# A change to a kernel

A Trainium2 kernel in Tile. Each change is traced through the code before it is run; then its result is given, and at the end why.

## The inputs

From the reference program:

~~~python
D_MODEL = 1024
BATCH = 1
SEQ = 256
DEPTH = 2
EPS = 1e-6
MLA_HEADS = 8
MLA_Q_LORA = 256
MLA_KV_LORA = 128
MLA_NOPE = 128
MLA_ROPE = 64
MLA_V = 128
MLA_QK = MLA_NOPE + MLA_ROPE
MLA_IN = MLA_Q_LORA + MLA_KV_LORA + MLA_ROPE
ROPE_THETA = 10000.0
Q_BLOCK = 128
MLSTM_HEADS = 8
MLSTM_V = D_MODEL // MLSTM_HEADS
MLSTM_QK = MLSTM_V // 2
MLSTM_QK_TOT = MLSTM_HEADS * MLSTM_QK
MLSTM_V_TOT = MLSTM_HEADS * MLSTM_V
MLSTM_IN = 2 * MLSTM_QK_TOT + MLSTM_V_TOT + D_MODEL + 2 * MLSTM_HEADS
MLSTM_CHUNK = 64
CONV_W = 4
GATE_CAP = 15.0
D_FF = 7 * D_MODEL // 2
N_EXPERTS = 8
TOP_K = 2
N_EVEN = (DEPTH + 1) // 2
N_ODD = DEPTH // 2
kernel_name = 'hybrid_mla_mlstm_moe_trunk'
~~~

The reference program's inputs, by name, type and shape:

~~~text
x: float32 [1, 256, 1024]
positions: int32 [1, 256]
norm_mix: float32 [2, 1024]
norm_ffn: float32 [2, 1024]
final_norm: float32 [1024]
mla_w_in: float32 [1, 1024, 448]
mla_q_norm: float32 [1, 256]
mla_w_qb: float32 [1, 256, 1536]
mla_kv_norm: float32 [1, 128]
mla_w_kvb: float32 [1, 128, 2048]
mla_w_out: float32 [1, 1024, 1024]
mlstm_w_in: float32 [1, 1024, 3088]
mlstm_conv_w: float32 [1, 4, 1024]
mlstm_conv_b: float32 [1, 1024]
mlstm_gate_b: float32 [1, 16]
mlstm_head_norm: float32 [1, 1024]
mlstm_w_out: float32 [1, 1024, 1024]
ffn_w_gate: float32 [1, 1024, 3584]
ffn_w_up: float32 [1, 1024, 3584]
ffn_w_down: float32 [1, 3584, 1024]
moe_router: float32 [1, 1024, 8]
moe_w_gate: float32 [1, 8, 1024, 3584]
moe_w_up: float32 [1, 8, 1024, 3584]
moe_w_down: float32 [1, 8, 3584, 1024]
~~~

## The kernel

This version passes the check below. Parts that the changes do not touch are left out, as marked.

~~~python
from contextlib import ExitStack
from functools import partial
import numpy as np
import concourse.bass as bass
import concourse.tile as tile
from concourse import mybir
from concourse.masks import make_identity
from concourse._compat import with_exitstack
F32 = mybir.dt.float32
F32R = mybir.dt.float32r
BF16 = mybir.dt.bfloat16
I32 = mybir.dt.int32
AF = mybir.ActivationFunctionType
OP = mybir.AluOpType
AX = mybir.AxisListType
P = 128
S = 256
NT = S // P
D = 1024
KB = D // P
EPS = 1e-6
HEADS = 8
Q_LORA, KV_LORA, NOPE, ROPE, VD = 256, 128, 128, 64, 128
QK = NOPE + ROPE
MLA_IN = Q_LORA + KV_LORA + ROPE
DFF = 3584
NCH = DFF // 512
NE = 8
MASKED = -1e30
SHIFT = 1000.0
TWO_PI = 6.283185307179586
NB_RAW = 9
NB_HI = 4
NB_LO = 4
AHEAD = 3
WARM1 = 8
WARM2 = 2
FIRST = 2
SECOND = 3
T_LAG = 2
START0 = 5
START1 = 1
# ... lines 43 to 45 left out
EARLY = (4, 0, 0), (4, 0, 1), (0, 0, 0), (0, 0, 1)
def _parts_of_two_pi():
    parts, rest = [], TWO_PI
    for bits in (8, 8, 8):
        m, e = np.frexp(rest)
        piece = float(np.ldexp(np.floor(m * 2**bits), e - bits))
        parts.append(piece)
        rest -= piece
    parts.append(float(np.float32(rest)))
    return parts
@with_exitstack
def trunk(ctx: ExitStack, tc: tile.TileContext, out, rope_inv, x, positions, norm_mix, norm_ffn,
          final_norm, mla_w_in, mla_q_norm, mla_w_qb, mla_kv_norm, mla_w_kvb, mla_w_out, mlstm_w_in,
          mlstm_conv_w, mlstm_conv_b, mlstm_gate_b, mlstm_head_norm, mlstm_w_out, ffn_w_gate,
          ffn_w_up, ffn_w_down, moe_router, moe_w_gate, moe_w_up, moe_w_down):
    nc = tc.nc
    one = ctx.enter_context(tc.tile_pool(name="one", bufs=1))
    weights = ctx.enter_context(tc.tile_pool(name="weights", bufs=1))
    big = ctx.enter_context(tc.tile_pool(name="big", bufs=1))
    work = ctx.enter_context(tc.tile_pool(name="work", bufs=2))
    psum = ctx.enter_context(tc.tile_pool(name="psum", bufs=1, space=bass.MemoryType.PSUM))
    count = [0]
    def uniq(name):
        count[0] += 1
        return f"{name}_{count[0]}"
    def const(shape, dtype, name):
        return one.tile(shape, dtype, name=name, tag=name)
    def bigt(shape, dtype, name):
        return big.tile(shape, dtype, name=uniq(name), tag="big", bufs=6)
    SHARED = {"lat": "hid", "qr": "act", "rope_u": "ye_hi", "rope_v": "ye_lo", "pr": "act", "pT": "hid",
              "conv": "hid", "qks": "act", "y": "hid",
              "pack0": "hT_hi", "pack1": "hT_lo", "pack2": "ye_hi", "pos_i": "oh", "pos_f": "oh", "ang": "ohT", "turns": "ohT",
              "rows": "hT_hi", "rb": "oh", "g_rows": "oh", "nM": "ye_hi", "gr": "ohT", "Mr": "ohT"}
    def tmp(shape, dtype, name):
        tag = SHARED.get(name, name)
        return work.tile(shape, dtype, name=uniq(name), tag=tag, bufs={"act": 3, "junk": 1}.get(tag, 2))
    def ps(tag, shape, dtype=F32):
        return psum.tile(shape, dtype, name=uniq("ps_" + tag), tag=tag, bufs=4)
    def load(src, shape, key=None):
        if key in early:
            return early.pop(key)
        n = int(np.prod(shape[1:]))
        t = weights.tile([P, 2048], F32, name=uniq("raw"), tag="raw", bufs=NB_RAW)
        v = t[:, :n]
        if len(shape) == 3:
            v = v.rearrange("p (k c) -> p k c", k=shape[1])
        nc.sync.dma_start(v, src)
        return v
    early = {}
    held = []
    def load_early(src, key):
        early[key] = bigt([P] + list(src.shape[1:]), F32, "early")
        nc.gpsimd.dma_start(early[key], src)
    class Stream:
        def __init__(self):
            self.items, self.ready, self.later, self.at = [], [], [], 0
        def piece(self, src, shape, use, after=None, key=None):
            raw = []
            def get(j):
                if not raw:
                    raw.append(load(src, shape, key))
                v = raw[0]
                return split(v[:, 2 * j:2 * j + 2] if shape[1] == 4 else v[:, j])
            self.items.append((lambda: get(0), lambda w: use(0, w), None))
            self.items.append((lambda: get(1), lambda w: use(1, w), after))
        def fill(self, upto):
            while len(self.ready) < upto and self.at + len(self.ready) < len(self.items):
                self.ready.append(self.items[self.at + len(self.ready)][0]())
        def soon(self, n, f):
            self.later.append([n, f])
        def run(self):
            while self.at < len(self.items):
                self.fill(AHEAD + 1)
                _, use, after = self.items[self.at]
                use(self.ready.pop(0))
                self.at += 1
                for entry in list(self.later):
# ... lines 123 to 128 left out
    def split(v, sub=nc.vector):
        shape = list(v.shape)
        n = int(np.prod(shape[1:]))
        hi = weights.tile([P, 1024], F32R, name=uniq("whi"), tag="whi", bufs=NB_HI)[:, :n]
        lo = weights.tile([P, 1024], F32R, name=uniq("wlo"), tag="wlo", bufs=NB_LO)[:, :n]
        if len(shape) == 3:
            hi = hi.rearrange("p (k c) -> p k c", k=shape[1])
            lo = lo.rearrange("p (k c) -> p k c", k=shape[1])
        with ExitStack() as order:
            if held:
                for ins in held.pop(0):
                    order.enter_context(tc.issue_after(ins))
            nc.scalar.copy(hi, v)
            if sub:
                sub.tensor_sub(lo, v, hi.bitcast(F32))
        return hi, lo
    def mm3(o, l, r, start, stop):
        nc.tensor.matmul(o, l[0], r[0], start=start, stop=False)
        nc.tensor.matmul(o, l[0], r[1], start=False, stop=False)
        nc.tensor.matmul(o, l[1], r[0], start=False, stop=stop)
    def cols(w):
        return w.rearrange("(k p) c -> p k c", p=P)
    ident = const([P, P], F32, "ident")
    make_identity(nc, ident)
    xs = const([P, NT, D], F32, "xs")
    xv = x.rearrange("o (b p) d -> p (o b) d", p=P)
    nc.sync.dma_start(xs[:, 0], xv[:, 0])
    nc.sync.dma_start(xs[:, 1], xv[:, 1])
    PACKS = [("pack0", [(norm_mix[0:1].rearrange("l (b p) -> (l b) p", p=P), 8)]),
# ... lines 158 to 163 left out
    NCOL = 83
    COL_MIX0, COL_Q, COL_KV, COL_FFN, COL_MIX1, COL_CW, COL_CB, COL_HN = 0, 8, 10, 11, 27, 35, 67, 75
    packs = []
    def load_pack(i, queue):
        name, parts = PACKS[i]
        n = sum(rows for _, rows in parts)
        pack = tmp([n, P], F32, name)
        at_row = 0
        for src, rows in parts:
            queue.dma_start(pack[at_row:at_row + rows], src)
            at_row += rows
        packs.append((pack, n))
    load_pack(0, nc.scalar)
    pos_i = tmp([NT, P], I32, "pos_i")
    nc.gpsimd.dma_start(pos_i, positions.rearrange("o (b p) -> (o b) p", p=P))
    inv = const([P, ROPE // 2], F32, "inv")
    nc.scalar.dma_start(inv, rope_inv.to_broadcast([P, ROPE // 2]))
    raw_in = [load(cols(mla_w_in[0])[:, 4 * i:4 * i + 4], [P, 4, MLA_IN]) for i in range(2)]
    load_pack(1, nc.sync)
    raw_qb = [load(cols(mla_w_qb[0])[:, k], [P, HEADS * QK]) for k in range(2)]
    raw_kvb = load(mla_w_kvb[0], [P, HEADS * (NOPE + VD)])
    load_pack(2, nc.sync)
    gate_b = const([P, 2 * HEADS], F32, "gate_b")
    nc.gpsimd.dma_start(gate_b, mlstm_gate_b.to_broadcast([P, 2 * HEADS]))
    raw_g = const([P, KB, 2 * HEADS], F32, "raw_g")
    nc.sync.dma_start(raw_g, cols(mlstm_w_in[0])[:, :, 3072:3088])
    wr = const([P, KB, NE], F32, "wr")
    nc.sync.dma_start(wr, cols(moe_router[0]))
    filler = const([P, 512], BF16, "filler")
    nc.vector.memset(filler, 1.0)
    def keep_warm(n):
        p = ps("b", [P, 512])
        for _ in range(n):
            nc.tensor.matmul(p, filler[:, :P], filler, start=True, stop=True)
    keep_warm(START0)
    identb = const([P, P], BF16, "identb")
    nc.gpsimd.tensor_copy(identb, ident)
    maskq = const([P, 3, P], BF16, "maskq")
    masks = const([P, 3, P], BF16, "masks")
    for m, sign in ((maskq, 1), (masks, -1)):
        nc.gpsimd.memset(m, 0.0)
        for b in (0, 2):
            nc.gpsimd.affine_select(out=m[:, b], in_=m[:, b], compare_op=OP.is_ge, fill=MASKED, base=0,
                                    pattern=[[-sign, P]], channel_multiplier=sign)
    upto = const([P, P], F32, "upto")
# ... lines 209 to 213 left out
    beforeb = const([P, P], BF16, "beforeb")
# ... lines 215 to 217 left out
    onesb = const([P, P], BF16, "onesb")
    nc.gpsimd.memset(onesb, 1.0)
    slots = const([P, S], F32, "slots")
    nc.gpsimd.iota(slots, pattern=[[1, S]], base=-int(SHIFT), channel_multiplier=0,
                   allow_small_or_imprecise_dtypes=True)
    earlier = const([P, NE, NE], F32, "earlier")
# ... lines 224 to 226 left out
    R = 32 + HEADS
# ... lines 228 to 233 left out
    col = const([P, NCOL], F32, "col")
    def to_columns(i, c0):
        pack, n = packs[i]
        p = ps("b", [P, n])
        nc.tensor.transpose(p, pack, ident[:n, :n])
        nc.vector.tensor_copy(col[:, c0:c0 + n], p)
    def gain(i):
        return col[:, i:i + 1]
# ... lines 242 to 254 left out
        for _ in range(3):
# ... lines 256 to 265 left out
    def rsqrt(ssq, scales, name):
        y, steps = rsqrt_steps(ssq, scales, name)
        for step in steps:
            step()
        return y
    def square_sum(src, acc):
        junk = tmp([P, 1024], BF16, "junk")[:, :int(np.prod(src.shape[1:]))]
        nc.scalar.activation(junk, src, AF.Square, accum_out=acc)
    class Turned:
        def __init__(self, gain0):
            self.gain0, self.p = gain0, {}
        def turn(self, b, h):
            for k in range(4 * h, 4 * h + 4):
                if b == 0 and k % 2 == 0:
                    self.p[k // 2] = ps("a", [P, 2, S])
                nc.tensor.transpose(self.p[k // 2][:, k % 2, b * P:(b + 1) * P], xs[:, b, k * P:(k + 1) * P], ident)
        def parts(self, h):
            if h == 0:
                self.pair = bigt([P, KB, S], F32R, "xT_hi"), bigt([P, KB, S], F32R, "xT_lo")
            for k in (4 * h, 4 * h + 2, 4 * h + 1, 4 * h + 3):
                last = gain_split(self.pair[0][:, k:k + 1], self.pair[1][:, k:k + 1], self.p[k // 2][:, k % 2:k % 2 + 1],
                           self.gain0 + k)
            held[:] = [[(), last], [(), held[-1] if held else (), last, last]][h]
        def done(self, b, h):
            if h == 1:
                for bb in range(NT):
                    self.turn(bb, b)
                self.parts(b)
            if (b, h) == (1, 1):
                self.ssq = tmp([P, NT], F32, "turned_s")
                for bb in range(NT):
                    square_sum(xs[:, bb], self.ssq[:, bb:bb + 1])
        def rsqrt(self, name):
            return rsqrt(self.ssq, [(0, NT, D)], name)
    def gain_split(hi, lo, t, i):
        n = t.shape[1]
        for j in range(n):
            first = nc.scalar.activation(hi[:, j], t[:, j], AF.Copy, scale=gain(i + j))
            second = nc.vector.scalar_tensor_tensor(lo[:, j], t[:, j], gain(i + j), hi[:, j].bitcast(F32),
                                                    op0=OP.mult, op1=OP.subtract)
        return first.ins, second.ins
    def tok(pair, k, b):
        return pair[0][:, k, b * P:(b + 1) * P], pair[1][:, k, b * P:(b + 1) * P]
    def at(pair, *idx):
        return pair[0][idx], pair[1][idx]
    def add_to_x(p, b, h):
        nc.vector.tensor_add(xs[:, b, h * 512:(h + 1) * 512], p, xs[:, b, h * 512:(h + 1) * 512])
    def in_order():
        return tc.manual_schedule(engines={nc.tensor.engine, nc.vector.engine, nc.scalar.engine})
    class Out:
        def __init__(self, w, done=None):
            self.w, self.done = w, done
            self.acc = {(b, h): ps("b", [P, 512]) for b in range(NT) for h in range(2)}
        def rows(self, i, pair, then=None):
            raw = load(cols(self.w)[:, 2 * i:2 * i + 2], [P, 2, D])
            wps = [split(raw[:, kk]) for kk in range(2)]
            if then:
                then()
            final = i == KB // 2 - 1
            order = [(kk, h, b) for kk in range(2) for h in range(2) for b in range(NT)]
            if final:
                order.sort(key=lambda o: o[1:])
            for kk, h, b in order:
                mm3(self.acc[b, h], tok(pair, kk, b), at(wps[kk], slice(None), slice(h * 512, h * 512 + 512)),
                    i + kk == 0, final and kk == 1)
                if final and kk == 1:
                    add_to_x(self.acc[b, h], b, h)
                    if self.done:
                        self.done(b, h)
    def rope_steps(dst, src, cb, sb, n, on=nc.vector):
        H = ROPE // 2
        cb = cb[:, None, :].to_broadcast([P, n, H])
        sb = sb[:, None, :].to_broadcast([P, n, H])
        steps = []
        for half, cu, cv, op in ((slice(0, H), cb, sb, on.tensor_sub), (slice(H, ROPE), sb, cb, on.tensor_add)):
            u = tmp([P, HEADS, H], F32, "rope_u")[:, :n]
            v = tmp([P, HEADS, H], F32, "rope_v")[:, :n]
            steps += [partial(on.tensor_mul, u, src[:, :, :H], cu),
                      partial(on.tensor_mul, v, src[:, :, H:], cv),
                      partial(op, dst[:, :, half], u, v)]
        return steps
    def rope(*args):
        for f in rope_steps(*args):
            f()
# ... lines 350 to 374 left out
    for part in _parts_of_two_pi():
# ... lines 376 to 380 left out
    def step(n=1):
        for _ in range(min(n, len(steps))):
            steps.pop(0)()
    aT = bigt([P, KB, S], F32R, "xT_hi"), bigt([P, KB, S], F32R, "xT_lo")
    def x_block(k):
        gain_split(aT[0][:, k:k + 1], aT[1][:, k:k + 1], x_p[k // 2][:, k % 2:k % 2 + 1], COL_MIX0 + k)
        step(2)
# ... lines 388 to 390 left out
    def in_split(i, sub=nc.vector):
        w = split(raw_in[i // 2][:, 2 * (i % 2):2 * (i % 2) + 2], sub)
        step(2)
        return w
    def in_products(i, w, b):
        for l, r in ((0, 0), (1, 0), (0, 1)):
            for kk in range(2):
                k = 2 * i + kk
                nc.tensor.matmul(proj[b][:, :MLA_IN], aT[l][:, k, b * P:(b + 1) * P], w[r][:, kk],
                                 start=k + l + r == 0, stop=k == KB - 1 and r == 1)
    def q_split(k, half, sub=nc.vector):
        return split(raw_qb[k][:, half * 4 * QK:(half + 1) * 4 * QK], sub)
    QSUB = nc.gpsimd, nc.gpsimd
# ... lines 404 to 426 left out
    def lat_squares(b):
        square_sum(proj[b][:, :Q_LORA], ssq[:, b:b + 1])
        square_sum(proj[b][:, Q_LORA:Q_LORA + KV_LORA], ssq[:, NT + b:NT + b + 1])
# ... lines 430 to 458 left out
    def lat_block(k):
        gain_split(cT_hi[:, k:k + 1], cT_lo[:, k:k + 1], lat_p[k % 2][:, k // 2:k // 2 + 1], COL_Q + k)
# ... lines 461 to 467 left out
    def q_rotary(wq4, b):
        p = ps("a", [P, 4, ROPE])
        for k in range(2):
            mm3(p, tok(cT, k, b), at(wq4[k], slice(None), slice(None), slice(NOPE, QK)), k == 0, k == 1)
        return p
    def by_head(wq):
        return [tuple(w.rearrange("p (h c) -> p h c", h=4) for w in wk) for wk in wq]
    qr_first = [q_rotary(by_head(wq_first), b) for b in range(NT)]
    rows = tmp([P, 2, S], F32, "rows")
# ... lines 477 to 490 left out
    def rotary_key():
        kr_p = ps("b", [P, S])
        for b in range(NT):
            kr = tmp([P, 2, ROPE], F32, "kr")
            cx = tmp([P, 2, ROPE // 2], F32, "cx")
            for i, table in enumerate((cos, sin)):
                nc.vector.tensor_scalar(cx[:, i], table[:, b], rx[:, b:b + 1], None, op0=OP.mult)
            rope(kr, lats[b][:, 384:].rearrange("p (n c) -> p n c", n=2), cx[:, 0], cx[:, 1], 2)
            nc.tensor.transpose(kr_p[:, b * P:(b + 1) * P], kr, ident)
        nc.scalar.copy(krT[:ROPE, 0], kr_p[:ROPE])
        nc.scalar.copy(krT[ROPE:, 1], kr_p[ROPE:])
    vt = bigt([P, NT, D], F32, "vt")
    probs, outs = [], []
    def attend(h, pr, q, k):
# ... lines 505 to 519 left out
        for b in range(NT):
            blk = slice(b, 2 * b + 1)
            nc.vector.tensor_scalar(pr[:, blk], pr[:, blk], sm[:, b:b + 1], None, op0=OP.mult)
    def heads_out(h2):
        o = ps("a", [P, 2, S])
        for j in range(2):
# ... lines 526 to 538 left out
    for half in range(2):
# ... lines 540 to 570 left out
        for b in range(NT):
            t = ps("a", [P, 2, P])
            for j in range(2):
                nc.tensor.transpose(t[:, j], qrs[b][:, 2 * j:2 * j + 2], ident)
            nc.scalar.copy(qrT[:, 2 * half:2 * half + 2, b * P:(b + 1) * P], t)
        pr4 = bigt([P, 4, 3, P], F32, "pr")
        for h in range(hs, hs + 4):
            if half and h % 2 == 0:
                outs.append(heads_out(h // 2 - 2))
            probs.append(pr4[:, h - hs])
            attend(h, probs[h], qT[:, h - hs], kT[:, h - hs])
    x_ffn = Turned(COL_FFN)
    out_mla = Out(mla_w_out[0], x_ffn.done)
    for h2 in range(HEADS // 2):
        if h2 >= 2:
            outs.append(heads_out(h2))
        if h2:
            out_mla.rows(h2 - 1, outs[h2 - 1])
    with in_order():
        out_mla.rows(HEADS // 2 - 1, outs[-1])
    class Chunk:
        def __init__(self, aT, r, nb, wg, wu, wd, c, down, before):
            self.nb, self.wd, self.c, self.down = nb, wd, c, down
            self.hid = []
            act = []
            for which, w in enumerate((wg, wu)):
                p = [ps("a", [P, 512]) for _ in range(nb)]
                for i in range(2):
                    raw = load(cols(w)[:, 4 * i:4 * i + 4, c * 512:(c + 1) * 512], [P, 4, 512])
                    for k2 in range(2):
                        wp = split(raw[:, 2 * k2:2 * k2 + 2])
                        for b in range(nb):
                            for kk in range(2):
                                k = 4 * i + 2 * k2 + kk
                                mm3(p[b], tok(aT, k, b), at(wp, slice(None), kk), k == 0, k == KB - 1)
                for b in range(nb):
                    if which == 0:
                        a = tmp([P, 512], F32, "act")
                        nc.scalar.activation(a, p[b], AF.Silu, scale=r[:, b:b + 1])
                        act.append(a)
                    else:
                        hid = tmp([P, 512], F32, "hid")
                        nc.vector.scalar_tensor_tensor(hid, p[b], r[:, b:b + 1], act[b], op0=OP.mult, op1=OP.mult)
                        self.hid.append(hid)
                if which == 0 and before:
                    before.transposed()
        def transposed(self, tags=("hT_hi", "hT_lo")):
            self.parts = parts = []
            for b in range(self.nb):
                t = ps("a", [P, 4, P])
                for j in range(4):
                    nc.tensor.transpose(t[:, j], self.hid[b][:, j * P:(j + 1) * P], ident)
                hi = tmp([P, 4, P], F32R, tags[0])
                lo = tmp([P, 4, P], F32R, tags[1])
                nc.scalar.copy(hi, t)
                nc.vector.tensor_sub(lo, t, hi.bitcast(F32))
                parts.append((hi, lo))
        def finish(self, i):
            k = 4 * self.c + 2 * i
            raw = load(cols(self.wd)[:, k:k + 2], [P, 2, D])
            self.down(self.c, i, self.parts, [split(raw[:, kk]) for kk in range(2)])
# ... lines 632 to 635 left out
    def dense_down(c, i, parts, wps):
# ... lines 637 to 640 left out
        for kk, h, b in order:
            first = c == 0 and i + kk == 0
            if first:
                acc_ffn[b, h] = ps("b", [P, 512])
            mm3(acc_ffn[b, h], at(parts[b], slice(None), 2 * i + kk),
                at(wps[kk], slice(None), slice(h * 512, h * 512 + 512)), first, final and kk == 1)
            if final and kk == 1:
                add_to_x(acc_ffn[b, h], b, h)
                x_mix.done(b, h)
    last = None
    for c in range(NCH):
        ch = Chunk(aT, r, NT, ffn_w_gate[0], ffn_w_up[0], ffn_w_down[0], c, dense_down, last)
        if last:
            last.finish(0)
            if c == NCH - 1:
                ch.transposed(("ye_hi", "ye_lo"))
            last.finish(1)
        last = ch
    last.finish(0)
    with in_order():
        last.finish(1)
    aT = x_mix.pair
    w1 = mlstm_w_in[0]
    wg = weights.tile([P, KB, 2, 2 * HEADS], F32R, name=uniq("whi"), tag="whi", bufs=NB_HI)
    nc.scalar.copy(wg[:, :, 0], raw_g)
    nc.vector.tensor_sub(wg[:, :, 1], raw_g, wg[:, :, 0].bitcast(F32))
    qk = bigt([P, KB, S], F32, "qk")
    def by_channel(piece):
        p2 = [ps("a", [P, 2, S]) for _ in range(2)]
        for i in range(2):
            raw = load(cols(w1)[:, 4 * i:4 * i + 4, piece * 512:(piece + 1) * 512], [P, 4, 512])
            for k2 in range(2):
                wp = split(raw[:, 2 * k2:2 * k2 + 2])
                for j in range(4):
                    for kk in range(2):
                        k = 4 * i + 2 * k2 + kk
                        mm3(p2[j // 2][:, j % 2], at(wp, slice(None), kk, slice(j * P, (j + 1) * P)),
                            at(aT, slice(None), k), k == 0 and j % 2 == 0, k == KB - 1 and j % 2 == 1)
        return p2
    def convolved(c, p):
        src = tmp([P, S], F32, "qks")
        nc.vector.tensor_mul(src, p, rb)
        cv = tmp([P, S], F32, "conv")
        nc.scalar.activation(cv, src, AF.Identity, scale=gain(COL_CW + 3 * 8 + c), bias=gain(COL_CB + c))
        on = nc.vector
        for d in range(1, 4):
            on.scalar_tensor_tensor(cv[:, d:], src[:, :S - d], gain(COL_CW + (3 - d) * 8 + c), cv[:, d:],
                                    op0=OP.mult, op1=OP.add)
        nc.scalar.activation(qk[:, c], cv, AF.Silu)
    pq = by_channel(0)
    rx = x_mix.rsqrt("mix1")
    rb_p = ps("b", [P, S])
    for b in range(NT):
        nc.tensor.matmul(rb_p[:, b * P:(b + 1) * P], rx[:, b:b + 1].to_broadcast([P, P]), ident, start=True, stop=True)
    rb = tmp([P, S], F32, "rb")
    nc.scalar.copy(rb, rb_p)
    G = 2 * HEADS
    rows_p = ps("b", [2 * G, S])
    for k in range(KB):
        for n in range(2):
            nc.tensor.matmul(rows_p, wg[:, k].rearrange("p a c -> p (a c)"), aT[n][:, k],
                             start=k + n == 0, stop=k == KB - 1 and n == 1)
    g_rows = tmp([2 * G, S], F32, "g_rows")
    nc.vector.tensor_copy(g_rows, rows_p)
    gl = const([P, NT, G], F32, "gl")
    gates_p = ps("b", [P, NT, 2, G])
# ... lines 707 to 740 left out
    for b in range(NT):
        nc.tensor.transpose(Mp[:, b], Mr[:HEADS, b * P:(b + 1) * P], ident[:HEADS, :HEADS])
    floor = const([P, NT, HEADS], F32, "floor")
    nc.vector.tensor_sub(floor, nF, Mp)
# ... lines 745 to 747 left out
    def by_token(c0):
        pv = [ps("a", [P, 512]) for _ in range(NT)]
        for i in range(2):
            raw = load(cols(w1)[:, 4 * i:4 * i + 4, c0:c0 + 512], [P, 4, 512])
            for k2 in range(2):
                wp = split(raw[:, 2 * k2:2 * k2 + 2])
                for b in range(NT):
                    for kk in range(2):
                        k = 4 * i + 2 * k2 + kk
                        mm3(pv[b], tok(aT, k, b), at(wp, slice(None), kk), k == 0, k == KB - 1)
        return pv
    vx = bigt([P, NT, HEADS, VD + 1], F32, "vx")
    nc.gpsimd.memset(vx[:, :, :, VD:], 1.0)
    for piece in range(2):
        pv = by_token(1024 + piece * 512)
        if piece == 0:
            for c in range(4):
                convolved(4 + c, pq[c // 2][:, c % 2])
        else:
            nc.scalar.activation(floor, floor, AF.Exp)
        for b in range(NT):
            nc.scalar.activation(vx[:, b, 4 * piece:4 * piece + 4, :VD], pv[b].rearrange("p (h c) -> p h c", h=4),
                                 AF.Copy, scale=rx[:, b:b + 1])
    wts = [bigt([P, 4, 3, P], F32, "wts") for _ in range(2)]
    for h in range(HEADS):
        e = ps("b", [P, 3, P])
        ef = e.rearrange("p a c -> p (a c)")
        nc.tensor.matmul(ef, identb, masks.rearrange("p a c -> p (a c)"), start=True, stop=False)
        nc.tensor.matmul(ef, pick[:, h:h + 1].to_broadcast([R, P]), nM.rearrange("p a c -> p (a c)"),
                         start=False, stop=True)
        ex = tmp([P, 3, P], F32, "pr")
# ... lines 779 to 781 left out
        part = slice((h % 2) * 64, (h % 2) * 64 + 64)
# ... lines 783 to 789 left out
    for h in range(HEADS):
# ... lines 791 to 796 left out
        nc.vector.scalar_tensor_tensor(dh, n[:, :, VD], -1.0, floor[:, :, h], op0=OP.mult, op1=OP.max)
        nc.vector.tensor_tensor(dh, n[:, :, VD], dh, op=OP.max)
        for b in range(NT):
            square_sum(n[:, b, :VD], hsq[:, 2 * h + b:2 * h + b + 1])
        hm.append(wt[:, 0:2])
        nc.vector.tensor_copy(hm[h], n[:, :, :VD])
    nc.vector.reciprocal(den, den)
# ... lines 804 to 806 left out
    nc.vector.tensor_mul(r, r, den)
    og = bigt([P, NT, D], F32, "og")
    for piece in range(2):
        pv = by_token(2048 + piece * 512)
        for b in range(NT):
            nc.scalar.activation(og[:, b, piece * 512:(piece + 1) * 512], pv[b], AF.Sigmoid, scale=rx[:, b:b + 1])
    for e, c, i in EARLY[:3]:
        load_early(cols(moe_w_down[0, e])[:, 4 * c + 2 * i:4 * c + 2 * i + 2], (e, c, i))
    xT = {}
    x_gain = bigt([P, NT, D], F32, "x_gain")
    ssq_h = const([P, 2, NT], F32, "ssq_h")
    lg = const([P, NT, NE], F32, "lg")
    lg_p = []
    gt = const([P, NT, NE, NE], F32, "gt")
    eq = const([P, NT, NE, NE], F32, "eq")
    rank = const([P, NT, NE], F32, "rank")
    sel = const([P, NT, NE], BF16, "sel")
    slot = const([P, NT, NE], F32, "slot")
    gains = []
    for h in range(2):
        gains.append(tmp([P, 512], F32, ("ye_hi", "ye_lo")[h]))
        nc.gpsimd.dma_start(gains[h], norm_ffn[1:2, h * 512:(h + 1) * 512].to_broadcast([P, 512]))
    def times_gain(b, h):
        part = slice(h * 512, (h + 1) * 512)
        nc.vector.tensor_mul(x_gain[:, b, part], xs[:, b, part], gains[h])
    def square(b, h):
        square_sum(xs[:, b, h * 512:(h + 1) * 512], ssq_h[:, h, b:b + 1])
    def transposed(b, h):
        t = ps("a", [P, 4, P])
        for j in range(4):
            nc.tensor.transpose(t[:, j], xs[:, b, (4 * h + j) * P:(4 * h + j + 1) * P], ident)
        xT[b, h] = tmp([P, 4, P], F32, "hid" if b and h else "act")
        nc.scalar.copy(xT[b, h], t)
    def logits(b, h):
        if not h:
            lg_p.append(ps("a", [P, NE]))
        for j in range(4):
            k = 4 * h + j
            nc.tensor.matmul(lg_p[b], xT[b, h][:, j], wr[:, k], start=k == 0, stop=k == KB - 1)
    def compare(b):
        full = [P, NE, NE]
        other = lg[:, b][:, None, :].to_broadcast(full)
        mine = lg[:, b][:, :, None].to_broadcast(full)
        nc.vector.tensor_copy(lg[:, b], lg_p[b])
        nc.vector.tensor_tensor(gt[:, b], other, mine, op=OP.is_gt)
        nc.vector.tensor_tensor(eq[:, b], other, mine, op=OP.is_equal)
        nc.vector.tensor_mul(eq[:, b], eq[:, b], earlier)
    def to_router(b, h):
        if h == 0:
            square(b, h)
            times_gain(b, h)
        elif b == 0:
            transposed(0, 0)
            transposed(1, 0)
            square(0, 1)
        else:
            transposed(0, 1)
            logits(0, 0)
            transposed(1, 1)
            logits(1, 0)
            logits(0, 1)
            times_gain(0, 1)
            times_gain(1, 1)
            square(1, 1)
            logits(1, 1)
    nc.vector.tensor_mul(wr, wr, col[:, COL_FFN + KB:COL_FFN + 2 * KB][:, :, None].to_broadcast([P, KB, NE]))
    out_mlstm = Out(mlstm_w_out[0], to_router)
    before = None
    for h2 in range(HEADS // 2):
        t = ps("a", [P, 2, S])
        y = tmp([P, 2, NT, VD], F32, "y")
        for j in range(2):
            h = 2 * h2 + j
            for b in range(NT):
                nc.vector.scalar_tensor_tensor(y[:, j, b], hm[h][:, b], r[:, 2 * h + b:2 * h + b + 1],
                                               og[:, b, h * VD:(h + 1) * VD], op0=OP.mult, op1=OP.mult)
                nc.tensor.transpose(t[:, j, b * P:(b + 1) * P], y[:, j, b], ident)
        hi = tmp([P, 2, S], F32R, "hT_hi")
        lo = tmp([P, 2, S], F32R, "hT_lo")
        gain_split(hi, lo, t, COL_HN + 2 * h2)
        if before:
            out_mlstm.rows(h2 - 1, before)
        before = hi, lo
    tokens, act, hid, hT, acc, frow = {}, {}, {}, {}, {}, []
    def expert_chunk(e, c):
        chunk = slice(c * 512, (c + 1) * 512)
        for w, after in ((moe_w_gate, gated), (moe_w_up, upped)):
            p = []
            for i in range(2):
                moe.piece(cols(w[0, e])[:, 4 * i:4 * i + 4, chunk], [P, 4, 512], partial(inner, e, i, p),
                          partial(after, e, c, p) if i else None)
    def inner(e, i, p, j, w):
        if i + j == 0:
            p.append(ps("a", [P, 512]))
        xg = tokens[e][0]
        for kk in range(2):
            k = 4 * i + 2 * j + kk
            mm3(p[0], (xg[:, 0, k], xg[:, 1, k]), at(w, slice(None), kk), k == 0, k == KB - 1)
    def gated(e, c, p):
        act[e, c] = tmp([P, 512], F32, "act")
        nc.scalar.activation(act[e, c], p[0], AF.Silu, scale=tokens[e][2])
        if c == 3 and e + 1 < NE:
# ... lines 909 to 919 left out
        def transposed():
            t = ps("a", [P, 4, P])
            for j in range(4):
                nc.tensor.transpose(t[:, j], h[:, j * P:(j + 1) * P], ident)
            hi = tmp([P, 4, P], F32R, "hT_hi")
            lo = tmp([P, 4, P], F32R, "hT_lo")
            nc.scalar.copy(hi, t)
            nc.vector.tensor_sub(lo, t, hi.bitcast(F32))
            hT[e, c] = hi, lo
        moe.soon(T_LAG, transposed)
    def expert_down(e, c):
        for i in range(2):
            moe.piece(cols(moe_w_down[0, e])[:, 4 * c + 2 * i:4 * c + 2 * i + 2], [P, 2, D], partial(outer, e, c, i),
                      partial(summed, e) if i and c == NCH - 1 else None, (e, c, i))
    def outer(e, c, i, j, w):
        k = 2 * i + j
        for h in range(2):
            if c + k == 0:
                acc[h] = ps("b", [P, 512])
            mm3(acc[h], at(hT[e, c], slice(None), k), at(w, slice(None), slice(h * 512, h * 512 + 512)),
                c + k == 0, c == NCH - 1 and k == 3)
# ... lines 941 to 956 left out
    def scatter(e, h, b, ye):
        ohT = tokens[e][1]
        p = ps("b", [P, 512])
        for n, part in enumerate(ye):
            nc.tensor.matmul(p, ohT[:, b * P:(b + 1) * P], part, start=n == 0, stop=n == 1)
        xo = xs[:, b, h * 512:(h + 1) * 512]
        nc.vector.scalar_tensor_tensor(xo, p, cw[:, b, e:e + 1], xo, op0=OP.mult, op1=OP.add)
    moe = Stream()
    for e in range(NE):
        for c in range(NCH):
            expert_chunk(e, c)
            if e + c:
                expert_down(*((e, c - 1) if c else (e - 1, NCH - 1)))
    expert_down(NE - 1, NCH - 1)
    for e, c, i in EARLY[3:]:
        load_early(cols(moe_w_down[0, e])[:, 4 * c + 2 * i:4 * c + 2 * i + 2], (e, c, i))
    region = ExitStack()
    region.enter_context(in_order())
    out_mlstm.rows(HEADS // 2 - 1, before, partial(moe.fill, FIRST))
    keep_warm(WARM1)
    for b in range(NT):
        compare(b)
    nc.vector.tensor_add(gt, gt, eq)
    nc.vector.tensor_reduce(rank, gt, axis=AX.X, op=OP.add)
    nc.vector.tensor_scalar(sel, rank, 2.0, None, op0=OP.is_lt)
    pp = ps("a", [P, 3, NE])
    nc.tensor.matmul(pp[:, 0], beforeb, sel[:, 0], start=True, stop=True)
    nc.tensor.matmul(pp[:, 1], onesb, sel[:, 0], start=True, stop=False)
    nc.tensor.matmul(pp[:, 1], beforeb, sel[:, 1], start=False, stop=True)
    nc.tensor.matmul(pp[:, 2], onesb, sel[:, 0], start=True, stop=False)
    nc.tensor.matmul(pp[:, 2], onesb, sel[:, 1], start=False, stop=True)
    keep_warm(WARM2)
    nc.vector.scalar_tensor_tensor(slot, sel, -SHIFT, pp[:, 0:2], op0=OP.mult, op1=OP.add)
    is1 = const([P, NT, NE], F32, "is1")
    is2 = const([P, NT, NE], F32, "is2")
    top = const([P, 2, NT], F32, "top")
    tt = const([P, NT, NE], F32, "tt")
    cw = const([P, NT, NE], F32, "cw")
    most = const([P, 1], F32, "most")
    over = const([1, 1], I32, "over")
    def two_best():
        nc.vector.tensor_scalar(is2, rank, 1.0, None, op0=OP.is_equal)
        nc.vector.tensor_reduce(top[:, 0], lg, axis=AX.X, op=OP.max)
        nc.vector.tensor_mul(tt, lg, is2)
        nc.vector.tensor_reduce(most, pp[:, 2], axis=AX.X, op=OP.max)
        nc.vector.tensor_reduce(top[:, 1], tt, axis=AX.X, op=OP.add)
    def their_weights():
        nc.vector.tensor_sub(top[:, 1], top[:, 1], top[:, 0])
        nc.vector.tensor_scalar(is1, rank, 0.0, None, op0=OP.is_equal)
        nc.vector.tensor_scalar(over, most[0:1], float(P), None, op0=OP.is_gt)
        nc.vector.tensor_mul(top[:, 1], top[:, 1], r)
        nc.scalar.activation(top[:, 0], top[:, 1], AF.Sigmoid, scale=-1.0)
        nc.scalar.activation(top[:, 1], top[:, 1], AF.Sigmoid)
    def combine_weights():
        for b in range(NT):
            nc.vector.tensor_scalar(cw[:, b], is1[:, b], top[:, 0, b:b + 1], None, op0=OP.mult)
        for b in range(NT):
            nc.vector.scalar_tensor_tensor(cw[:, b], is2[:, b], top[:, 1, b:b + 1], cw[:, b], op0=OP.mult, op1=OP.add)
    def one_hot(e, base):
        oh = tmp([P, NT, P], F32, "oh")
        for b in range(NT):
            nc.vector.tensor_scalar(oh[:, b], slots[:, base:base + P], slot[:, b, e:e + 1], None, op0=OP.is_equal)
        return oh
    def by_slot(oh, dtype):
        ohT = tmp([P, S], dtype, "ohT")
        t = ps("a", [P, S])
        for b in range(NT):
            nc.tensor.transpose(t[:, b * P:(b + 1) * P], oh[:, b], ident)
        nc.scalar.copy(ohT, t)
        return ohT
    def scales(oh):
        p = ps("a", [P, 1])
        for b in range(NT):
            nc.tensor.matmul(p, oh[:, b], r[:, b:b + 1], start=b == 0, stop=b == NT - 1)
        scale = tmp([P, 1], F32, "scale")
        nc.vector.tensor_copy(scale, p)
        return scale
    def gathered(oh, k4):
        t = ps("a", [P, 4, P])
        for b in range(NT):
            for j in range(4):
                k = 4 * k4 + j
                nc.tensor.matmul(t[:, j], x_gain[:, b, k * P:(k + 1) * P], oh[:, b],
                                 start=b + j == 0, stop=b == NT - 1 and j == 3)
        return t
    def gather(oh, pair, k4):
        t = gathered(oh, k4)
        hi, lo = pair[:, 0, 4 * k4:4 * k4 + 4], pair[:, 1, 4 * k4:4 * k4 + 4]
        nc.scalar.copy(hi, t)
        nc.vector.tensor_sub(lo, t, hi.bitcast(F32))
    oh = one_hot(0, 0)
    ssq = tmp([P, NT], F32, "moe_s")
    nc.vector.tensor_add(ssq, ssq_h[:, 0], ssq_h[:, 1])
    r = rsqrt(ssq, [(0, NT, D)], "moe")
    moe.fill(SECOND)
    pair = bigt([P, 2, KB, P], F32R, "xg")
    for k4 in range(2):
        gather(oh, pair, k4)
    tokens[0] = pair, by_slot(oh, F32R), scales(oh)
    moe.soon(1, two_best)
    moe.soon(2, their_weights)
# ... lines 1058 to 1060 left out
    rv = nc.values_load(over[0:1, 0:1], min_val=0, max_val=1)
    xg = bigt([P, KB, P], F32, "xg")
    with tc.If(rv > 0):
        for e in range(NE):
# ... lines 1065 to 1103 left out
    halves = [slice(0, 512), slice(512, 1024)]
    xg = bigt([P, NT, D], F32, "xg")
    for b in range(NT):
        ssq = tmp([P, 2], F32, "fin_s")
        for h, part in enumerate(halves):
            square_sum(xs[:, b, part], ssq[:, h:h + 1])
            nc.gpsimd.tensor_mul(xg[:, b, part], xs[:, b, part], frow[0][:, part])
        both = tmp([P, 1], F32, "fin_b")
        nc.vector.tensor_add(both, ssq[:, 0:1], ssq[:, 1:2])
        r = rsqrt(both, [(0, 1, D)], "fin")
        nc.scalar.activation(xg[:, b, halves[0]], xg[:, b, halves[0]], AF.Copy, scale=r)
        nc.vector.tensor_scalar(xg[:, b, halves[1]], xg[:, b, halves[1]], r, None, op0=OP.mult)
        for part in halves:
            nc.sync.dma_start(ov[:, b, part], xg[:, b, part])
_INS = ["x", "positions", "norm_mix", "norm_ffn", "final_norm", "mla_w_in", "mla_q_norm", "mla_w_qb",
        "mla_kv_norm", "mla_w_kvb", "mla_w_out", "mlstm_w_in", "mlstm_conv_w", "mlstm_conv_b",
        "mlstm_gate_b", "mlstm_head_norm", "mlstm_w_out", "ffn_w_gate", "ffn_w_up", "ffn_w_down",
        "moe_router", "moe_w_gate", "moe_w_up", "moe_w_down"]
def kernel(**inputs):
    import concourse.bacc as bacc
    from concourse.bass_utils import run_bass_kernel_spmd as run
    nc = bacc.Bacc("TRN2", target_bir_lowering=False, num_devices=1)
    power = (10000.0 ** (np.arange(0, ROPE, 2) / ROPE)).astype(np.float32)
    inv = (np.float32(1.0) / power)[None, :]
    arrays = {"rope_inv_dram": np.ascontiguousarray(inv)}
    args = {"rope_inv": nc.dram_tensor("rope_inv_dram", inv.shape, F32, kind="ExternalInput").ap()}
    for name in _INS:
        a = np.ascontiguousarray(inputs[name])
        arrays[f"{name}_dram"] = a
        args[name] = nc.dram_tensor(f"{name}_dram", a.shape, mybir.dt.from_np(a.dtype), kind="ExternalInput").ap()
    args["out"] = nc.dram_tensor("out_dram", (1, S, D), F32, kind="ExternalOutput").ap()
    with tile.TileContext(nc) as tc:
        trunk(tc, **args)
    r = run(nc, [arrays], core_ids=[0])
    return r.results[0]["out_dram"]
~~~

## The check

Each version is built for the chip and then run in the instruction-level simulator with its race detector on. The run must end, and the outputs must be finite and agree with the reference within bounds. A version can fail by a data race, a semaphore race, a deadlock, NaN or inf, wrong values, a read of memory that it has not written, or a refusal by the build. The simulator fills memory that was never written with NaN and refuses most reads of bytes that still belong to an earlier tile. Tile gives a tile its slot at its first write; tiles of one tag take their slots in the order in which the code first writes them, while other ready work may be reordered; a deadlock over slots is found when the kernel is built.

## Change 1, to the kernel above

~~~diff
--- before.py
+++ after.py
@@ -33,7 +33,9 @@
 NB_HI = 4
 NB_LO = 4
 AHEAD = 3
-WARM1 = 8
+WARM1 = 0
+PER = 1
+POOL = 0
 WARM2 = 2
 FIRST = 2
 SECOND = 3
@@ -57,7 +59,7 @@
 def trunk(ctx: ExitStack, tc: tile.TileContext, out, rope_inv, x, positions, norm_mix, norm_ffn,
           final_norm, mla_w_in, mla_q_norm, mla_w_qb, mla_kv_norm, mla_w_kvb, mla_w_out, mlstm_w_in,
           mlstm_conv_w, mlstm_conv_b, mlstm_gate_b, mlstm_head_norm, mlstm_w_out, ffn_w_gate,
-          ffn_w_up, ffn_w_down, moe_router, moe_w_gate, moe_w_up, moe_w_down):
+          ffn_w_up, ffn_w_down, moe_w_gate, moe_w_up, moe_w_down, router_rows):
     nc = tc.nc
     one = ctx.enter_context(tc.tile_pool(name="one", bufs=1))
     weights = ctx.enter_context(tc.tile_pool(name="weights", bufs=1))
@@ -93,6 +95,7 @@
         return v
     early = {}
     held = []
+    chores = []
     def load_early(src, key):
         early[key] = bigt([P] + list(src.shape[1:]), F32, "early")
         nc.gpsimd.dma_start(early[key], src)
@@ -134,6 +137,9 @@
         if len(shape) == 3:
             hi = hi.rearrange("p (k c) -> p k c", k=shape[1])
             lo = lo.rearrange("p (k c) -> p k c", k=shape[1])
+        for _ in range(PER):
+            if chores:
+                chores.pop(0)()
         with ExitStack() as order:
             if held:
                 for ins in held.pop(0):
@@ -187,8 +193,6 @@
     nc.gpsimd.dma_start(gate_b, mlstm_gate_b.to_broadcast([P, 2 * HEADS]))
     raw_g = const([P, KB, 2 * HEADS], F32, "raw_g")
     nc.sync.dma_start(raw_g, cols(mlstm_w_in[0])[:, :, 3072:3088])
-    wr = const([P, KB, NE], F32, "wr")
-    nc.sync.dma_start(wr, cols(moe_router[0]))
     filler = const([P, 512], BF16, "filler")
     nc.vector.memset(filler, 1.0)
     def keep_warm(n):
@@ -588,6 +592,32 @@
             out_mla.rows(h2 - 1, outs[h2 - 1])
     with in_order():
         out_mla.rows(HEADS // 2 - 1, outs[-1])
+    ffn_gain = []
+    for h in range(2):
+        ffn_gain.append(tmp([P, 512], F32, ("ye_hi", "ye_lo")[h]))
+        nc.gpsimd.dma_start(ffn_gain[h], norm_ffn[1:2, h * 512:(h + 1) * 512].to_broadcast([P, 512]))
+    def router_pair(g):
+        t = bigt([P, 2, D], F32, "wr")
+        nc.gpsimd.dma_start(t, router_rows[None, 2 * g:2 * g + 2].to_broadcast([P, 2, D]))
+        return t
+    def times_ffn_gain(t, h):
+        part = slice(h * 512, (h + 1) * 512)
+        nc.gpsimd.tensor_mul(t[:, :, part], t[:, :, part], ffn_gain[h][:, None, :].to_broadcast([P, 2, 512]))
+    def dot(acc, a, b):
+        junk = tmp([P, 1024], BF16, "junk")
+        nc.vector.tensor_tensor_reduce(junk, a, b, 1.0, 0.0, OP.mult, OP.add, acc)
+    wr = [router_pair(g) for g in range(NE // 2)]
+    for t in wr:
+        for h in range(2):
+            times_ffn_gain(t, h)
+    wo_wr = const([P, KB, NE], F32, "wo_wr")
+    x_wr = const([P, NT, NE], F32, "x_wr")
+    w_out_piece = {}
+    def out_dot(k, e):
+        if k % 2 == 0 and e == 0:
+            w_out_piece[0] = load(cols(mlstm_w_out[0])[:, k:k + 2], [P, 2, D])
+        dot(wo_wr[:, k, e:e + 1], w_out_piece[0][:, k % 2], wr[e // 2][:, e % 2])
+    chores += [partial(out_dot, k, e) for k in range(KB) for e in range(NE)]
     class Chunk:
         def __init__(self, aT, r, nb, wg, wu, wd, c, down, before):
             self.nb, self.wd, self.c, self.down = nb, wd, c, down
@@ -659,6 +689,8 @@
     last.finish(0)
     with in_order():
         last.finish(1)
+    while chores:
+        chores.pop(0)()
     aT = x_mix.pair
     w1 = mlstm_w_in[0]
     wg = weights.tile([P, KB, 2, 2 * HEADS], F32R, name=uniq("whi"), tag="whi", bufs=NB_HI)
@@ -687,6 +719,16 @@
             on.scalar_tensor_tensor(cv[:, d:], src[:, :S - d], gain(COL_CW + (3 - d) * 8 + c), cv[:, d:],
                                     op0=OP.mult, op1=OP.add)
         nc.scalar.activation(qk[:, c], cv, AF.Silu)
+    def x_dot(b, e):
+        dot(x_wr[:, b, e:e + 1], xs[:, b], wr[e // 2][:, e % 2])
+    def again(g):
+        wr[g] = router_pair(g)
+        for h in range(2):
+            times_ffn_gain(wr[g], h)
+    chores += [partial(x_dot, b, e) for e in range(4) for b in range(NT)]
+    chores[4:4] = [partial(again, 2)]
+    chores += [partial(again, 3)]
+    chores += [partial(x_dot, b, e) for e in range(4, 8) for b in range(NT)]
     pq = by_channel(0)
     rx = x_mix.rsqrt("mix1")
     rb_p = ps("b", [P, S])
@@ -756,6 +798,11 @@
                         k = 4 * i + 2 * k2 + kk
                         mm3(pv[b], tok(aT, k, b), at(wp, slice(None), kk), k == 0, k == KB - 1)
         return pv
+    while chores:
+        chores.pop(0)()
+    wo_pair = const([P, KB, 2, NE], F32R, "wo_pair")
+    nc.scalar.copy(wo_pair[:, :, 0], wo_wr)
+    nc.vector.tensor_sub(wo_pair[:, :, 1], wo_wr, wo_pair[:, :, 0].bitcast(F32))
     vx = bigt([P, NT, HEADS, VD + 1], F32, "vx")
     nc.gpsimd.memset(vx[:, :, :, VD:], 1.0)
     for piece in range(2):
@@ -812,11 +859,9 @@
             nc.scalar.activation(og[:, b, piece * 512:(piece + 1) * 512], pv[b], AF.Sigmoid, scale=rx[:, b:b + 1])
     for e, c, i in EARLY[:3]:
         load_early(cols(moe_w_down[0, e])[:, 4 * c + 2 * i:4 * c + 2 * i + 2], (e, c, i))
-    xT = {}
     x_gain = bigt([P, NT, D], F32, "x_gain")
     ssq_h = const([P, 2, NT], F32, "ssq_h")
     lg = const([P, NT, NE], F32, "lg")
-    lg_p = []
     gt = const([P, NT, NE, NE], F32, "gt")
     eq = const([P, NT, NE, NE], F32, "eq")
     rank = const([P, NT, NE], F32, "rank")
@@ -831,46 +876,57 @@
         nc.vector.tensor_mul(x_gain[:, b, part], xs[:, b, part], gains[h])
     def square(b, h):
         square_sum(xs[:, b, h * 512:(h + 1) * 512], ssq_h[:, h, b:b + 1])
-    def transposed(b, h):
-        t = ps("a", [P, 4, P])
-        for j in range(4):
-            nc.tensor.transpose(t[:, j], xs[:, b, (4 * h + j) * P:(4 * h + j + 1) * P], ident)
-        xT[b, h] = tmp([P, 4, P], F32, "hid" if b and h else "act")
-        nc.scalar.copy(xT[b, h], t)
-    def logits(b, h):
-        if not h:
-            lg_p.append(ps("a", [P, NE]))
-        for j in range(4):
-            k = 4 * h + j
-            nc.tensor.matmul(lg_p[b], xT[b, h][:, j], wr[:, k], start=k == 0, stop=k == KB - 1)
-    def compare(b):
+    def compare():
         full = [P, NE, NE]
-        other = lg[:, b][:, None, :].to_broadcast(full)
-        mine = lg[:, b][:, :, None].to_broadcast(full)
-        nc.vector.tensor_copy(lg[:, b], lg_p[b])
-        nc.vector.tensor_tensor(gt[:, b], other, mine, op=OP.is_gt)
-        nc.vector.tensor_tensor(eq[:, b], other, mine, op=OP.is_equal)
-        nc.vector.tensor_mul(eq[:, b], eq[:, b], earlier)
-    def to_router(b, h):
-        if h == 0:
-            square(b, h)
-            times_gain(b, h)
-        elif b == 0:
-            transposed(0, 0)
-            transposed(1, 0)
-            square(0, 1)
-        else:
-            transposed(0, 1)
-            logits(0, 0)
-            transposed(1, 1)
-            logits(1, 0)
-            logits(0, 1)
-            times_gain(0, 1)
-            times_gain(1, 1)
-            square(1, 1)
-            logits(1, 1)
-    nc.vector.tensor_mul(wr, wr, col[:, COL_FFN + KB:COL_FFN + 2 * KB][:, :, None].to_broadcast([P, KB, NE]))
-    out_mlstm = Out(mlstm_w_out[0], to_router)
+        for b in range(NT):
+            other = lg[:, b][:, None, :].to_broadcast(full)
+            mine = lg[:, b][:, :, None].to_broadcast(full)
+            nc.vector.tensor_tensor(gt[:, b], other, mine, op=OP.is_gt)
+            nc.vector.tensor_tensor(eq[:, b], other, mine, op=OP.is_equal)
+            nc.vector.tensor_mul(eq[:, b], eq[:, b], earlier)
+        nc.vector.tensor_add(gt, gt, eq)
+        nc.vector.tensor_reduce(rank, gt, axis=AX.X, op=OP.add)
+        nc.vector.tensor_scalar(sel, rank, 2.0, None, op0=OP.is_lt)
+    l_rows = ps("a", [2 * NE, S])
+    def logit_rows(i, pair):
+        for j in range(2):
+            k = 2 * i + j
+            for n in range(2):
+                nc.tensor.matmul(l_rows, wo_pair[:, k].rearrange("p a e -> p (a e)"), pair[n][:, j],
+                                 start=k + n == 0, stop=k == KB - 1 and n == 1)
+    def logit_copy():
+        l_sb.append(tmp([2 * NE, S], F32, "g_rows"))
+        nc.scalar.copy(l_sb[0], l_rows)
+    l_sb, l_p, pp = [], [], []
+    def logits():
+        l_p.append(ps("a", [P, NT, 2, NE]))
+        for b in range(NT):
+            nc.tensor.transpose(l_p[0][:, b].rearrange("p a c -> p (a c)"), l_sb[0][:, b * P:(b + 1) * P],
+                                ident[:2 * NE, :2 * NE])
+        nc.vector.tensor_add(lg, x_wr, l_p[0][:, :, 0])
+        nc.vector.tensor_add(lg, lg, l_p[0][:, :, 1])
+        compare()
+    def places():
+        pp.append(ps("a", [P, 3, NE]))
+        p = pp[0]
+        nc.tensor.matmul(p[:, 0], beforeb, sel[:, 0], start=True, stop=True)
+        nc.tensor.matmul(p[:, 1], onesb, sel[:, 0], start=True, stop=False)
+        nc.tensor.matmul(p[:, 1], beforeb, sel[:, 1], start=False, stop=True)
+        nc.tensor.matmul(p[:, 2], onesb, sel[:, 0], start=True, stop=False)
+        nc.tensor.matmul(p[:, 2], onesb, sel[:, 1], start=False, stop=True)
+        nc.vector.scalar_tensor_tensor(slot, sel, -SHIFT, p[:, 0:2], op0=OP.mult, op1=OP.add)
+        ohs.append(one_hot(0, 0))
+    ohs = []
+    def one_hot(e, base):
+        oh = tmp([P, NT, P], F32, "oh")
+        for b in range(NT):
+            nc.vector.tensor_scalar(oh[:, b], slots[:, base:base + P], slot[:, b, e:e + 1], None, op0=OP.is_equal)
+        return oh
+    def to_experts(b, h):
+        times_gain(b, h)
+        square(b, h)
+        (logits, places, None, None)[2 * h + b] and (logits, places, None, None)[2 * h + b]()
+    out_mlstm = Out(mlstm_w_out[0], to_experts)
     before = None
     for h2 in range(HEADS // 2):
         t = ps("a", [P, 2, S])
@@ -887,6 +943,7 @@
         if before:
             out_mlstm.rows(h2 - 1, before)
         before = hi, lo
+        logit_rows(h2, before)
     tokens, act, hid, hT, acc, frow = {}, {}, {}, {}, {}, []
     def expert_chunk(e, c):
         chunk = slice(c * 512, (c + 1) * 512)
@@ -972,21 +1029,8 @@
         load_early(cols(moe_w_down[0, e])[:, 4 * c + 2 * i:4 * c + 2 * i + 2], (e, c, i))
     region = ExitStack()
     region.enter_context(in_order())
+    logit_copy()
     out_mlstm.rows(HEADS // 2 - 1, before, partial(moe.fill, FIRST))
-    keep_warm(WARM1)
-    for b in range(NT):
-        compare(b)
-    nc.vector.tensor_add(gt, gt, eq)
-    nc.vector.tensor_reduce(rank, gt, axis=AX.X, op=OP.add)
-    nc.vector.tensor_scalar(sel, rank, 2.0, None, op0=OP.is_lt)
-    pp = ps("a", [P, 3, NE])
-    nc.tensor.matmul(pp[:, 0], beforeb, sel[:, 0], start=True, stop=True)
-    nc.tensor.matmul(pp[:, 1], onesb, sel[:, 0], start=True, stop=False)
-    nc.tensor.matmul(pp[:, 1], beforeb, sel[:, 1], start=False, stop=True)
-    nc.tensor.matmul(pp[:, 2], onesb, sel[:, 0], start=True, stop=False)
-    nc.tensor.matmul(pp[:, 2], onesb, sel[:, 1], start=False, stop=True)
-    keep_warm(WARM2)
-    nc.vector.scalar_tensor_tensor(slot, sel, -SHIFT, pp[:, 0:2], op0=OP.mult, op1=OP.add)
     is1 = const([P, NT, NE], F32, "is1")
     is2 = const([P, NT, NE], F32, "is2")
     top = const([P, 2, NT], F32, "top")
@@ -998,7 +1042,7 @@
         nc.vector.tensor_scalar(is2, rank, 1.0, None, op0=OP.is_equal)
         nc.vector.tensor_reduce(top[:, 0], lg, axis=AX.X, op=OP.max)
         nc.vector.tensor_mul(tt, lg, is2)
-        nc.vector.tensor_reduce(most, pp[:, 2], axis=AX.X, op=OP.max)
+        nc.vector.tensor_reduce(most, pp[0][:, 2], axis=AX.X, op=OP.max)
         nc.vector.tensor_reduce(top[:, 1], tt, axis=AX.X, op=OP.add)
     def their_weights():
         nc.vector.tensor_sub(top[:, 1], top[:, 1], top[:, 0])
@@ -1012,11 +1056,6 @@
             nc.vector.tensor_scalar(cw[:, b], is1[:, b], top[:, 0, b:b + 1], None, op0=OP.mult)
         for b in range(NT):
             nc.vector.scalar_tensor_tensor(cw[:, b], is2[:, b], top[:, 1, b:b + 1], cw[:, b], op0=OP.mult, op1=OP.add)
-    def one_hot(e, base):
-        oh = tmp([P, NT, P], F32, "oh")
-        for b in range(NT):
-            nc.vector.tensor_scalar(oh[:, b], slots[:, base:base + P], slot[:, b, e:e + 1], None, op0=OP.is_equal)
-        return oh
     def by_slot(oh, dtype):
         ohT = tmp([P, S], dtype, "ohT")
         t = ps("a", [P, S])
@@ -1044,7 +1083,7 @@
         hi, lo = pair[:, 0, 4 * k4:4 * k4 + 4], pair[:, 1, 4 * k4:4 * k4 + 4]
         nc.scalar.copy(hi, t)
         nc.vector.tensor_sub(lo, t, hi.bitcast(F32))
-    oh = one_hot(0, 0)
+    oh = ohs[0]
     ssq = tmp([P, NT], F32, "moe_s")
     nc.vector.tensor_add(ssq, ssq_h[:, 0], ssq_h[:, 1])
     r = rsqrt(ssq, [(0, NT, D)], "moe")
@@ -1118,7 +1157,7 @@
 _INS = ["x", "positions", "norm_mix", "norm_ffn", "final_norm", "mla_w_in", "mla_q_norm", "mla_w_qb",
         "mla_kv_norm", "mla_w_kvb", "mla_w_out", "mlstm_w_in", "mlstm_conv_w", "mlstm_conv_b",
         "mlstm_gate_b", "mlstm_head_norm", "mlstm_w_out", "ffn_w_gate", "ffn_w_up", "ffn_w_down",
-        "moe_router", "moe_w_gate", "moe_w_up", "moe_w_down"]
+        "moe_w_gate", "moe_w_up", "moe_w_down"]
 def kernel(**inputs):
     import concourse.bacc as bacc
     from concourse.bass_utils import run_bass_kernel_spmd as run
@@ -1131,6 +1170,9 @@
         a = np.ascontiguousarray(inputs[name])
         arrays[f"{name}_dram"] = a
         args[name] = nc.dram_tensor(f"{name}_dram", a.shape, mybir.dt.from_np(a.dtype), kind="ExternalInput").ap()
+    rows = np.ascontiguousarray(np.swapaxes(inputs["moe_router"][0], 0, 1))
+    arrays["router_rows_dram"] = rows
+    args["router_rows"] = nc.dram_tensor("router_rows_dram", rows.shape, F32, kind="ExternalInput").ap()
     args["out"] = nc.dram_tensor("out_dram", (1, S, D), F32, kind="ExternalOutput").ap()
     with tile.TileContext(nc) as tc:
         trunk(tc, **args)
~~~

### Trace

1. The hunks in order.
 - Constants: `WARM1 = 0`, `PER = 1`, `POOL = 0`.
 - Signature and inputs: `moe_router` goes, `router_rows` comes, a DRAM tensor of shape [8, 1024].
 - `chores`: a list; `split` pops one entry each time, before its copy and subtract.
 - Old `wr` const and its load: removed.
 - After `out_mla`: `ffn_gain`, two [P, 512] tiles in tags `ye_hi` and `ye_lo`; `wr`, four [P, 2, D] tiles in tag `big`; consts `wo_wr`, `x_wr`; `out_dot` chores with loads in tag `raw`; `dot` with output in `junk`.
 - After the dense layer: the chores are flushed.
 - Before `pq = by_channel(0)`: `x_dot` and `again` chores; they are flushed before `vx`; const `wo_pair` is written.
 - Router: `transposed`, `logits(b, h)`, `keep_warm` and the late place products go. `logit_rows`, `logit_copy`, `logits`, `places` and an earlier `one_hot` come, on PSUM tag `a` and tag `oh`.
 - `pp` becomes a list; `oh = ohs[0]`.

2. Names and shapes. `trunk(tc, **args)` passes by name, so `router_rows` arrives wherever it stands. `router_rows[None, 2 * g:2 * g + 2]` is [1, 2, 1024], broadcast to [P, 2, D]. `rows` is `moe_router[0]` with its axes swapped, so row e is the weight vector of expert e. These fit.

3. Operands of `dot`. Both inputs are in SBUF and 1024 long, the output is a bf16 [P, 1024], and the accumulator is a float32 [P, 1] slice. Every input starts at partition 0, so the different-quadrant hazard of VectorE does not arise. `times_ffn_gain` runs on GpSimd with SBUF only. Nothing here touches PSUM illegally.

4. Space. New consts are `wo_wr` 8·8·4 = 256 bytes, `x_wr` 2·8·4 = 64 and `wo_pair` 8·2·8·4 = 512. The old `wr` gives back 256. Growth is 576 bytes per partition; the pools keep their slot counts. The total cannot be formed with lines left out, and the growth is small.

5. Count of chores. There are 8·8 = 64 `out_dot` entries. Chunk 0 makes 2·2·2 = 8 splits. Each later chunk makes 8, plus 4 in the `finish` calls of the one before, so 12. After chunk 4 that is 8 + 48 = 56, and the last 8 go in chunk 5. Is `w_out_piece[0]` overwritten too early? A reload happens at k even, e = 0, after all 16 dots of the previous pair are issued. One raw tile is held over 16 splits, in which about 8 other raw loads occur, against `NB_RAW = 9`; all its readers stand earlier in the code than any load that could need its slot. No cycle there.

6. Tag `big`, six slots of about 8 KiB. During the dense layer: `x_ffn` hi and lo, plus `wr[0..3]`, makes 6. The next first writes are `x_mix.pair`, at `done(0, 1)` in the last `finish(1)`. By then the ffn pair has had its last read in the up product of chunk 6, so 2 slots are free. The old `wr[2]` and `wr[3]` have their last read in the `out_dot` chores, so they free slots for `again(2)` and `again(3)`. The count closes at 6. The order in this tag is `x_mix.pair`, then the tiles of `again(2)` and `again(3)`.

7. Tags `ye_hi` and `ye_lo`. `bufs={"act": 3, "junk": 1}.get(tag, 2)` gives each 2 slots. `ffn_gain[0]` takes one slot of `ye_hi` and `ffn_gain[1]` one of `ye_lo`. When is the last read? `again(g)` calls `times_ffn_gain(wr[g], h)`, which reads `ffn_gain[h]`; `again(3)` is a chore added after the dense layer. So both gain tiles live through the whole dense layer.

8. Other users of these tags in that interval. The chunk loop has
 `if c == NCH - 1: ch.transposed(("ye_hi", "ye_lo"))`.
 With NCH = 7 this is c = 6. `transposed` loops over `range(self.nb)`, nb = NT = 2:
 - b = 0: `hi = tmp([P, 4, P], F32R, tags[0])`, first written by `nc.scalar.copy(hi, t)`; it takes the second slot of `ye_hi`.
 - b = 1: another `hi` in `ye_hi`; it needs a third tile at once.
 `ye_lo` has the same count: `ffn_gain[1]`, `lo` of b = 0, `lo` of b = 1. In the version before the change no gain tile was there, so 2 of 2 sufficed.

9. Can the slot of b = 0 come free first? Its last readers are the `dense_down` products of `last.finish(0)` and `last.finish(1)` for c = 6: `mm3(acc_ffn[b, h], at(parts[b], ...), ...)`. The list `order` is partly left out, but the second `finish` stands under `in_order()`, which fixes TensorE's order, and each of the four (b, h) accumulators needs its products. Sorted by h and b as in `Out`, the products of b = 1, h = 0 precede those of b = 0, h = 1; in the unsorted (kk, h, b) order they do as well within each kk. So b = 0 is released only after a product that reads b = 1, whose tile has no slot.

10. Can the gain tile come free first, with the scheduler running `again(3)` ahead? `again(3)` writes a new `big` tile through `router_pair(3)`, and first writes of one tag keep the code order. `x_mix.pair` stands before it. That pair is first written by `gain_split` in `parts(0)`, from transposes of `xs[:, 0]` after `add_to_x(acc_ffn[0, 1], 0, 1)`, when `acc_ffn[0, 1]` is final. Under `in_order()` that accumulator's last products follow those of b = 1, h = 0 on TensorE. So `again(3)` waits for the pair, the pair for the products of b = 1, these for the `hi` tile of b = 1, and that for `ffn_gain[0]`, which is held until `again(3)`. The cycle is closed.

11. Would the order of the splits loosen this? The `again` chores are appended after `while chores: chores.pop(0)()`, so none of them can be traced inside the dense layer. The cycle depends on slots and on the fixed order under `in_order()`, not on timing.

12. The rest, briefly. `to_experts` is called in the order (0,0), (1,0), (0,1), (1,1), as (b, h), so index 2h + b gives `logits`, then `places`. `ohs` and `one_hot` are defined before the call. `logit_copy` follows the last `logit_rows`. `l_rows` has one opening `start` at k + n = 0, over all its columns. `x_wr` is complete after the second flush. The algebra is `x·w + y·(W_out·w)`, with the gain folded into w, and `wo_pair` supplies hi and lo halves. `lg` is no longer copied from PSUM but formed by two additions, each with one PSUM input. No wrong value is visible there.

13. Weighing. Steps 7 to 10 show three simultaneously live tiles in a tag with two slots, in both `ye_hi` and `ye_lo`, with every release behind the blocked write. No competing earlier fault was found: operands are legal and growth is small. The forecast is a deadlock over slots, found while the kernel is being built, at the first write of the b = 1 tile in `ch.transposed(("ye_hi", "ye_lo"))`.

Verdict before the run: it deadlocks (chance of passing: 4 in 100).

### Result

The version deadlocked.

~~~text
DeadlockException: Deadlock detected!
Tile ye_hi_588_2764 (needed by I-2766, InstTensorCopy from kernel.py::655) is waiting for a slot of tag 'ye_hi' of pool 'work' (bufs=2); all of that tag's slots are held by ye_hi_216_1051, ye_hi_585_2755.
Tile whi_614_2920 (needed by I-2921, InstTensorCopy from kernel.py::697) is waiting for a slot of tag 'whi' of pool 'weights' (bufs=4); all of that tag's slots are held by whi_596_2804, whi_598_2808, whi_601_2840, whi_603_2844.
Tile raw_776_3723 (needed by I-3724, InstDMACopy from kernel.py::94) is waiting for a slot of tag 'raw' of pool 'weights' (bufs=9); all of that tag's slots are held by raw_618_2926, raw_625_2988, raw_656_3165, raw_663_3229, raw_683_3320, raw_688_3354, raw_703_3424, raw_708_3458, raw_771_3689.
If the tiles on a line above must be live at the same time, raise bufs= for their tag or give some of them another tag.
  line 1177, in kernel: with tile.TileContext(nc) as tc:
~~~

## Trying a fix

Steps 7 to 10 found it: `ye_hi_588_2764` is the b = 1 `hi`; the holders are `ffn_gain[0]` (216) and the b = 0 `hi` (585). `ye_lo` has the same count. A repair must end the gain tiles before the dense layer; reloading them in `again` adds no space.

~~~diff
--- before.py
+++ after.py
@@ -594,7 +594,9 @@
         out_mla.rows(HEADS // 2 - 1, outs[-1])
     ffn_gain = []
-    for h in range(2):
-        ffn_gain.append(tmp([P, 512], F32, ("ye_hi", "ye_lo")[h]))
-        nc.gpsimd.dma_start(ffn_gain[h], norm_ffn[1:2, h * 512:(h + 1) * 512].to_broadcast([P, 512]))
+    def load_ffn_gain():
+        ffn_gain[:] = [tmp([P, 512], F32, tag) for tag in ("ye_hi", "ye_lo")]
+        for h in range(2):
+            nc.gpsimd.dma_start(ffn_gain[h], norm_ffn[1:2, h * 512:(h + 1) * 512].to_broadcast([P, 512]))
+    load_ffn_gain()
     def router_pair(g):
         t = bigt([P, 2, D], F32, "wr")
@@ -723,4 +725,5 @@
         dot(x_wr[:, b, e:e + 1], xs[:, b], wr[e // 2][:, e % 2])
     def again(g):
+        load_ffn_gain()
         wr[g] = router_pair(g)
         for h in range(2):
~~~

The first gain tiles now end with the eight multiplies before the dense layer, so both transposed tiles fit. Each `again` takes one slot per tag and frees it after its own multiplies, which leaves the other for `nM`, likely written nearby and read late. No space is added. The risks are a later slot cycle in `big` around `again(3)` and `qk`, whose count closes at six, and router values or races that the deadlock hid. Chance of passing: 77 in 100.

The patched version passed the check.

The run confirms that ending the gain tiles before the dense layer breaks the cycle; the patched version was not run on a chip. The patch cures the fault for the check. It adds four small DMAs, two in each `again`; one reload beside `def again(g)` would add two. The lines that first write `nM` are left out, so what the try says of its slot rests in part on lines not printed; the pass shows only that no deadlock arose there. "must end the gain tiles before the dense layer" is too strong: another tag for them, space permitting, would also do.

## Why change 1 failed

The deciding rule stands in the stated check: tiles of one tag take their slots in the order of their first writes. The slot count is in the code. Before the change no gain tile spanned the chunks, so the last chunk's two `hi` tiles and two `lo` tiles had both slots of their tags to themselves. The `whi` and `raw` lines of the message are later work queued behind the cycle.

On a chip. The build stops while the instructions are being ordered, so no program exists and nothing reaches a chip.

The trace in hindsight. The forecast was right, and by the cause reported. Steps 7 and 8 decided it, and step 10 closed the cycle.

Step 10 is false in one detail, "from transposes of `xs[:, 0]`". `done(0, 1)` runs `self.turn(bb, b)` for bb = 0 and 1 with b = 0, so the first 512 columns of both token blocks are transposed. The pair therefore depends by data on the second block's h = 0 sum, and the cycle is tighter than stated.

Step 6 gives an incomplete order and count for tag `big`: it leaves out `qk`, a tile of that tag first written in `convolved`, after `x_mix.pair`. The six slots still suffice, because the first four `x_dot` chores end the use of `wr[0]`, so the slots of `wr[0]`, `wr[2]` and `wr[3]` can serve `qk` and the two new tiles. The patched version leaves this tag as it was, and its pass shows no deadlock there.

Step 9 leans on the left-out `order` in `dense_down`. The message confirms its result, with the first block's tile still holding its slot. The blocked `ye_lo` tile of step 13 is not in the message; the `ye_hi` wait comes before it.

To carry over. When a change keeps a tile in a shared tag for a later re-use, list every other tile of that tag first written before its last read, and count those live together against `bufs`. If the count exceeds it, check whether the last use of every tile that holds a slot, the late reader's included, waits on the blocked tile.
